# First full version of the fused hybrid mixer, conv-FFN and per-layer-embedding block, run in two sequence halves with split float32r matmuls

A Trainium2 kernel in Tile, reviewed for correctness before it was run.

## The reference

~~~python
import jax, jax.numpy as jnp
from jax import lax
import numpy as np
D_MODEL = 1024
BATCH = 1
SEQ = 2048
DEPTH = 1
HEAD_DIM = 64
D_MIX = D_MODEL
RG_WIDTH = 3 * D_MIX // 8
HG_WIDTH = 3 * D_MIX // 8
SC_WIDTH = D_MIX - RG_WIDTH - HG_WIDTH
RG_HEADS = RG_WIDTH // HEAD_DIM
HG_HEADS = HG_WIDTH // HEAD_DIM
RG_CONV = 4
SC_CONV = 3
FFN_CONV = 3
RG_C = 8.0
HG_CHUNK = 64
D_FF = 2816
PLE_DIM = 256
EPS = 1e-6
PROJ_SIZES = [RG_WIDTH, RG_WIDTH,
              HG_WIDTH, HG_WIDTH, HG_WIDTH, HG_WIDTH,
              SC_WIDTH, SC_WIDTH, SC_WIDTH]
N_PROJ = sum(PROJ_SIZES)
PROJ_SPLITS = [int(s) for s in np.cumsum(PROJ_SIZES)[:-1]]
kernel_name = 'hymba_style_rglru_hgrn2_shortconv_hybrid'
def rmsnorm(x, gain):
    xf = x.astype(jnp.float32)
    y = xf * lax.rsqrt(jnp.mean(xf * xf, axis=-1, keepdims=True) + EPS)
    return (y * gain.astype(jnp.float32)).astype(x.dtype)
def head_rmsnorm(y, gain):
    b, t, w = y.shape
    yh = y.reshape(b, t, w // HEAD_DIM, HEAD_DIM)
    yh = yh * lax.rsqrt(jnp.mean(yh * yh, axis=-1, keepdims=True) + EPS)
    return yh.reshape(b, t, w) * gain.astype(jnp.float32)
def causal_dwconv(x, w):
    k = w.shape[0]
    return lax.conv_general_dilated(
        x, w[:, None, :].astype(x.dtype), window_strides=(1,), padding=[(k - 1, 0)],
        dimension_numbers=('NWC', 'WIO', 'NWC'), feature_group_count=x.shape[-1])
def _linear_combine(c1, c2):
    a1, b1 = c1
    a2, b2 = c2
    return a1 * a2, a2 * b1 + b2
def rglru_group(u_in, gate_in, conv_w, conv_b, w_r, b_r, w_i, b_i, lam, gain):
    b, t, _ = u_in.shape
    u = (causal_dwconv(u_in, conv_w) + conv_b.astype(u_in.dtype)).astype(jnp.float32)
    uh = u.reshape(b, t, RG_HEADS, HEAD_DIM)
    r = jax.nn.sigmoid(jnp.einsum('btnd,nde->btne', uh, w_r.astype(jnp.float32))
                       + b_r.astype(jnp.float32)).reshape(b, t, RG_WIDTH)
    ig = jax.nn.sigmoid(jnp.einsum('btnd,nde->btne', uh, w_i.astype(jnp.float32))
                        + b_i.astype(jnp.float32)).reshape(b, t, RG_WIDTH)
    log_a = -RG_C * r * jax.nn.softplus(-lam.astype(jnp.float32))
    a = jnp.exp(log_a)
    beta = jnp.sqrt(-jnp.expm1(2.0 * log_a))
    _, h = lax.associative_scan(_linear_combine, (a, beta * ig * u), axis=1)
    return head_rmsnorm(h * jax.nn.gelu(gate_in.astype(jnp.float32)), gain)
def hgrn2_group(q, f_raw, v, g, lb, gain):
    b, t, _ = q.shape
    nc = t // HG_CHUNK
    qf = jax.nn.silu(q.astype(jnp.float32)) * HEAD_DIM ** -0.5
    f = lb + (1.0 - lb) * jax.nn.sigmoid(f_raw.astype(jnp.float32))
    log_f = jnp.log(f)
    k = 1.0 - f
    def to_chunks(u):
        return u.reshape(b, nc, HG_CHUNK, HG_HEADS, HEAD_DIM).transpose(1, 0, 3, 2, 4)
    mask = jnp.tril(jnp.ones((HG_CHUNK, HG_CHUNK), dtype=bool))[:, :, None]
    def step(S, inp):
        qc, kc, vc, lfc = inp
        G = jnp.cumsum(lfc, axis=2)
        o_inter = jnp.einsum('bhtk,bhkv->bhtv', qc * jnp.exp(G), S)
        diff = G[:, :, :, None, :] - G[:, :, None, :, :]
        decay = jnp.where(mask, jnp.exp(jnp.minimum(diff, 0.0)), 0.0)
        scores = jnp.einsum('bhtk,bhsk,bhtsk->bhts', qc, kc, decay)
        o_intra = jnp.einsum('bhts,bhsv->bhtv', scores, vc)
        G_last = G[:, :, -1:, :]
        S_new = (jnp.exp(G_last[:, :, 0, :])[..., None] * S
                 + jnp.einsum('bhsk,bhsv->bhkv', kc * jnp.exp(G_last - G), vc))
        return S_new, o_inter + o_intra
    S0 = jnp.zeros((b, HG_HEADS, HEAD_DIM, HEAD_DIM), jnp.float32)
    _, o = lax.scan(step, S0, (to_chunks(qf), to_chunks(k),
                               to_chunks(v.astype(jnp.float32)), to_chunks(log_f)))
    o = o.transpose(1, 0, 3, 2, 4).reshape(b, t, HG_WIDTH)
    return head_rmsnorm(o, gain) * jax.nn.silu(g.astype(jnp.float32))
def shortconv_group(bg, cg, v, conv_w, gain):
    y = bg * causal_dwconv(cg * v, conv_w)
    return head_rmsnorm(y.astype(jnp.float32), gain)
def conv_ffn(h, w_up, conv_w, w_down):
    gu = causal_dwconv(h @ w_up, conv_w)
    g, u = jnp.split(gu, 2, axis=-1)
    return (jax.nn.silu(g) * u) @ w_down
def setup_inputs(seed: int = 0) -> dict:
    key = jax.random.key(seed)
    ks = jax.random.split(key, 24)
    n = jax.random.normal
    f32 = jnp.float32
    u = jax.random.uniform(ks[10], (DEPTH, RG_WIDTH), f32, 0.9, 0.999)
    a0 = u ** (1.0 / RG_C)
    rg_lambda = jnp.log(a0) - jnp.log1p(-a0)
    return {
        'x': n(ks[0], (BATCH, SEQ, D_MODEL), f32),
        'p': n(ks[1], (DEPTH, BATCH, SEQ, PLE_DIM), f32),
        'norm_mix_gain': 1.0 + 0.02 * n(ks[2], (DEPTH, D_MODEL), f32),
        'w_in': n(ks[3], (DEPTH, D_MODEL, N_PROJ), f32) * D_MODEL ** -0.5,
        'rg_conv_w': n(ks[4], (DEPTH, RG_CONV, RG_WIDTH), f32) * RG_CONV ** -0.5,
        'rg_conv_b': 0.01 * n(ks[5], (DEPTH, RG_WIDTH), f32),
        'rg_w_r': n(ks[6], (DEPTH, RG_HEADS, HEAD_DIM, HEAD_DIM), f32) * HEAD_DIM ** -0.5,
        'rg_b_r': 0.01 * n(ks[7], (DEPTH, RG_HEADS, HEAD_DIM), f32),
        'rg_w_i': n(ks[8], (DEPTH, RG_HEADS, HEAD_DIM, HEAD_DIM), f32) * HEAD_DIM ** -0.5,
        'rg_b_i': 0.01 * n(ks[9], (DEPTH, RG_HEADS, HEAD_DIM), f32),
        'rg_lambda': rg_lambda,
        'hg_lower_bounds': 0.1 * n(ks[11], (DEPTH, HG_WIDTH), f32),
        'sc_conv_w': n(ks[12], (DEPTH, SC_CONV, SC_WIDTH), f32) * SC_CONV ** -0.5,
        'mix_out_gain': 1.0 + 0.02 * n(ks[13], (DEPTH, D_MIX), f32),
        'w_out': n(ks[14], (DEPTH, D_MIX, D_MODEL), f32) * D_MIX ** -0.5,
        'norm_ffn_gain': 1.0 + 0.02 * n(ks[15], (DEPTH, D_MODEL), f32),
        'ffn_w_up': n(ks[16], (DEPTH, D_MODEL, 2 * D_FF), f32) * D_MODEL ** -0.5,
        'ffn_conv_w': n(ks[17], (DEPTH, FFN_CONV, 2 * D_FF), f32) * FFN_CONV ** -0.5,
        'ffn_w_down': n(ks[18], (DEPTH, D_FF, D_MODEL), f32) * D_FF ** -0.5,
        'ple_w_proj': n(ks[19], (DEPTH, PLE_DIM, D_MODEL), f32) * PLE_DIM ** -0.5,
        'ple_w_gate': n(ks[20], (DEPTH, D_MODEL, D_MODEL), f32) * D_MODEL ** -0.5,
        'final_norm_gain': 1.0 + 0.02 * n(ks[21], (D_MODEL,), f32),
    }
def reference(x, p, norm_mix_gain, w_in, rg_conv_w, rg_conv_b, rg_w_r, rg_b_r, rg_w_i, rg_b_i,
              rg_lambda, hg_lower_bounds, sc_conv_w, mix_out_gain, w_out, norm_ffn_gain,
              ffn_w_up, ffn_conv_w, ffn_w_down, ple_w_proj, ple_w_gate, final_norm_gain):
    dt = x.dtype
    sm = jax.nn.softmax(hg_lower_bounds.astype(jnp.float32), axis=0)
    lower_bound = jnp.cumsum(sm, axis=0) - sm[0:1]
    for i in range(DEPTH):
        h = rmsnorm(x, norm_mix_gain[i])
        z = h @ w_in[i]
        a_u, a_gate, b_q, b_f, b_v, b_g, c_b, c_c, c_v = jnp.split(z, PROJ_SPLITS, axis=-1)
        g_a, g_b, g_c = jnp.split(mix_out_gain[i], [RG_WIDTH, RG_WIDTH + HG_WIDTH])
        y_a = rglru_group(a_u, a_gate, rg_conv_w[i], rg_conv_b[i], rg_w_r[i], rg_b_r[i],
                          rg_w_i[i], rg_b_i[i], rg_lambda[i], g_a)
        y_b = hgrn2_group(b_q, b_f, b_v, b_g, lower_bound[i], g_b)
        y_c = shortconv_group(c_b, c_c, c_v, sc_conv_w[i], g_c)
        y = jnp.concatenate([y_a, y_b, y_c], axis=-1).astype(dt)
        x = x + y @ w_out[i]
        x = x + conv_ffn(rmsnorm(x, norm_ffn_gain[i]), ffn_w_up[i], ffn_conv_w[i], ffn_w_down[i])
        gate = jax.nn.sigmoid((x @ ple_w_gate[i]).astype(jnp.float32))
        x = x + (gate * (p[i] @ ple_w_proj[i]).astype(jnp.float32)).astype(dt)
    return rmsnorm(x, final_norm_gain)
_drawn_inputs = setup_inputs
def setup_inputs(seed=0):
    import zlib
    import numpy as np
    out = dict(_drawn_inputs(seed))
    spreads = {}
    factors = {'rg_b_r': 23.712,
     'rg_b_i': 8.0,
     'mix_out_gain': 4.031,
     'norm_ffn_gain': 5.063,
     'final_norm_gain': 7.536}
    for name, (base, spread) in spreads.items():
        noise = np.random.default_rng([zlib.crc32(name.encode()), seed]).standard_normal(out[name].shape)
        drawn = base * np.exp(spread * noise) if base else spread * noise
        out[name] = __import__('jax').numpy.asarray(drawn.astype(out[name].dtype))
    for name, factor in factors.items():
        out[name] = (out[name] * factor).astype(out[name].dtype)
    return out
~~~

## The kernel

A first version; none has passed the check yet.

The kernel computes the whole block in a channels-on-partitions layout, in two halves of 1024 tokens, carrying conv tails, the RG-LRU state and the HGRN2 state between halves. Large projections use a three-product hi/lo float32r split to stay close to fp32. HGRN2 replaces the pairwise decay tensor with six doubling levels: Q and K absorb block products of f, and masked score pieces are merged into one `acc` tile per c, which holds both heads. Norms use small matmuls for cross-partition sums and broadcasts, and Tile supplies all the ordering.

~~~python
from contextlib import ExitStack
import numpy as np
import concourse.bass as bass
import concourse.tile as tile
from concourse import mybir
from concourse._compat import with_exitstack
F32 = mybir.dt.float32
F32R = mybir.dt.float32r
I32 = mybir.dt.int32
AF = mybir.ActivationFunctionType
ALU = mybir.AluOpType
AX = mybir.AxisListType
P = 128
SEQ = 2048
NH = 2
TH = SEQ // NH
CH = 512
NC = TH // CH
D = 1024
KD = D // P
DFF = 2816
NJ = DFF // P
PLE = 256
NP = PLE // P
EPS = 1e-6
C = 64
NL = 6
JG = 4
VCOLS = [("g1", 8), ("g2", 8), ("g3", 8), ("gm", 8), ("rcw", 12), ("rcb", 3), ("rbr", 3), ("rbi", 3),
         ("lam", 3), ("hlb", 3), ("scw", 6), ("fcw", 132)]
VOFF = {}
NV = 0
for _n, _w in VCOLS:
    VOFF[_n] = NV
    NV += _w
KIDENT, KONES, KBLK = 0, 128, 256
NK = 384
@with_exitstack
def trunk(ctx, tc, xT, pT, w_in, w_out, w_up, w_down, w_pp, w_pg, wr_bd, wi_bd, vecs, consts, masks, out):
    nc = tc.nc
    cp = ctx.enter_context(tc.tile_pool(name="cp", bufs=1))
    wp = ctx.enter_context(tc.tile_pool(name="wp", bufs=3))
    hp = ctx.enter_context(tc.tile_pool(name="hp", bufs=NC * KD))
    xp = ctx.enter_context(tc.tile_pool(name="xp", bufs=KD))
    tp = ctx.enter_context(tc.tile_pool(name="tp", bufs=9))
    sp = ctx.enter_context(tc.tile_pool(name="sp", bufs=4))
    mm = ctx.enter_context(tc.tile_pool(name="mm", bufs=3, space=bass.MemoryType.PSUM))
    sm = ctx.enter_context(tc.tile_pool(name="sm", bufs=2, space=bass.MemoryType.PSUM))
    ACT = nc.scalar.activation
    TT = nc.vector.tensor_tensor
    TS = nc.vector.tensor_scalar
    STT = nc.vector.scalar_tensor_tensor
    MUL, ADD, SUB = ALU.mult, ALU.add, ALU.subtract
    MM = nc.tensor.matmul
    uid = [0]
    def nm(s):
        uid[0] += 1
        return f"{s}_{uid[0]}"
    def t4(n=TH, dt=F32):
        return tp.tile([P, n], dt, tag="t4", name=nm("t4"))
    def t2(n=CH):
        return sp.tile([P, n], F32, tag="t2", name=nm("t2"))
    def ps2(n=TH):
        return mm.tile([P, n], F32, tag="mm", name=nm("ps2"))
    def ps1(n=CH):
        return sm.tile([P, n], F32, tag="sm", name=nm("ps1"))
    kt = cp.tile([P, NK], F32, name="kt")
    nc.sync.dma_start(kt, consts)
    ident = kt[:, KIDENT : KIDENT + P]
    onecol = kt[:, KONES : KONES + 1]
    blk = kt[:, KBLK : KBLK + P]
    vt = cp.tile([P, NV], F32, name="vt")
    nc.sync.dma_start(vt, vecs)
    def vec(name, i):
        o = VOFF[name] + i
        return vt[:, o : o + 1]
    epsc = cp.tile([P, 1], F32, name="epsc")
    nc.vector.memset(epsc, EPS)
    def load_w(src, n=D):
        raw = wp.tile([P, D], F32, tag="wr", name=nm("wr"), bufs=3)
        dst = raw[:, :n]
        if len(src.shape) == 3:
            dst = dst.rearrange("p (a b) -> p a b", b=src.shape[2])
        nc.sync.dma_start(dst, src)
        w = wp.tile([P, 2, D], F32R, tag="wh", name=nm("wh"), bufs=3)
        ACT(w[:, 0, :n], raw[:, :n], AF.Copy)
        TT(w[:, 1, :n], raw[:, :n], w[:, 0, :n].bitcast(F32), op=SUB)
        return w
    def mm3(ps, terms):
        n = len(terms)
        for i, (wh, wl, rh, rl) in enumerate(terms):
            MM(ps, wh, rh, start=(i == 0), stop=False)
            MM(ps, wh, rl, start=False, stop=False)
            MM(ps, wl, rh, start=False, stop=(i == n - 1))
    def wslice(w, k):
        return w[:, 0, k * P : (k + 1) * P], w[:, 1, k * P : (k + 1) * P]
    def proj(ps, w, hs):
        mm3(ps, [(*wslice(w, k), hs[k][:, 0, :], hs[k][:, 1, :]) for k in range(len(hs))])
    def split_h(src):
        t = hp.tile([P, 2, CH], F32R, tag="h", name=nm("h"))
        ACT(t[:, 0, :], src, AF.Copy)
        TT(t[:, 1, :], src, t[:, 0, :].bitcast(F32), op=SUB)
        return t
    def norm_bcast(srcs):
        acc = None
        for s in srcs:
            sq = t2()
            ACT(sq, s, AF.Square)
            if acc is None:
                acc = sq
            else:
                TT(acc, acc, sq, op=ADD)
        pm = ps1(4)
        for t in range(4):
            MM(pm[:, t : t + 1], acc[:, t * P : (t + 1) * P], onecol, start=True, stop=True)
        v = sp.tile([P, 16], F32, tag="tiny", name=nm("v"), bufs=2)
        m, r, s, u = (v[:, 4 * i : 4 * i + 4] for i in range(4))
        TS(m, pm, 1.0 / D, EPS, op0=MUL, op1=ADD)
        ACT(s, m, AF.Sqrt)
        nc.vector.reciprocal(r, s)
        TT(u, r, r, op=MUL)
        TT(u, u, m, op=MUL)
        TS(u, u, -0.5, 1.5, op0=MUL, op1=ADD)
        TT(r, r, u, op=MUL)
        pr = ps1()
        for t in range(4):
            MM(pr[:, t * P : (t + 1) * P], r[:, t : t + 1].to_broadcast([P, P]), ident, start=True, stop=True)
        return pr
    def head_norm(y, gain, scale=1.0):
        sq = t4()
        ACT(sq, y, AF.Square, scale=scale)
        pm = ps2()
        for c in range(NC):
            MM(pm[:, c * CH : (c + 1) * CH], blk, sq[:, c * CH : (c + 1) * CH], start=True, stop=True)
        ACT(sq, pm, AF.Ln, bias=epsc)
        ACT(sq, sq, AF.Exp, scale=-0.5)
        STT(y, y, gain, sq, op0=MUL, op1=MUL)
    ms = cp.tile([P, 64], F32, name="ms")
    nc.vector.memset(ms, 0.0)
    lam = vt[:, VOFF["lam"] : VOFF["lam"] + 3]
    c_neg, c_y, c_s, c_s2, c_p, nc8, pc8 = (ms[:, 3 * i : 3 * i + 3] for i in range(7))
    TS(c_neg, lam, -1.0, None, op0=MUL)
    TT(c_y, lam, c_neg, op=ALU.min)
    ACT(c_y, c_y, AF.Exp)
    TS(c_s, c_y, 2.0, None, op0=ADD)
    nc.vector.reciprocal(c_s2, c_s)
    TT(c_s, c_y, c_s2, op=MUL)
    TT(c_s2, c_s, c_s, op=MUL)
    nc.vector.memset(c_p, 1.0 / 17)
    for i in (15, 13, 11, 9, 7, 5, 3, 1):
        TT(c_p, c_p, c_s2, op=MUL)
        TS(c_p, c_p, 1.0 / i, None, op0=ADD)
    TT(c_p, c_p, c_s, op=MUL)
    TS(c_neg, c_neg, 0.0, None, op0=ALU.max)
    STT(c_p, c_p, 2.0, c_neg, op0=MUL, op1=ADD)
    TS(pc8, c_p, 8.0, None, op0=MUL)
    TS(nc8, c_p, -8.0, None, op0=MUL)
    lbw, lbs, hlb, hom = (ms[:, 24 + 3 * i : 27 + 3 * i] for i in range(4))
    hl = vt[:, VOFF["hlb"] : VOFF["hlb"] + 3]
    TT(lbw, hl, hl, op=SUB)
    ACT(lbw, lbw, AF.Exp)
    nc.vector.reciprocal(lbs, lbw)
    TT(lbw, lbw, lbs, op=MUL)
    TT(hlb, lbw, lbw, op=SUB)
    TS(hom, hlb, -1.0, 1.0, op0=MUL, op1=ADD)
    g8 = ms[:, 40:43]
    TS(g8, vt[:, VOFF["gm"] + 3 : VOFF["gm"] + 6], 0.125, None, op0=MUL)
    rgw = cp.tile([P, 2, 3, P], F32, name="rgw")
    nc.scalar.dma_start(rgw[:, 0], wr_bd)
    nc.scalar.dma_start(rgw[:, 1], wi_bd)
    mk = cp.tile([P, NL, C], I32, name="mk")
    nc.scalar.dma_start(mk, masks)
    utail = cp.tile([P, 3, 3], F32, name="utail")
    ctail = cp.tile([P, 2, 2], F32, name="ctail")
    ftail = cp.tile([P, 2 * NJ, 2], F32, name="ftail")
    hcar = cp.tile([P, 3], F32, name="hcar")
    scar = cp.tile([P, 3, C], F32, name="scar")
    nc.vector.memset(hcar, 0.0)
    nc.vector.memset(scar, 0.0)
    def conv(dst, src, taps, bias, tail, first, last):
        n = len(taps)
        if bias is None:
            ACT(dst, src, AF.Copy, scale=taps[0])
        else:
            ACT(dst, src, AF.Identity, scale=taps[0], bias=bias)
        for d in range(1, n):
            STT(dst[:, d:TH], src[:, 0 : TH - d], taps[d], dst[:, d:TH], op0=MUL, op1=ADD)
            if not first:
                STT(dst[:, 0:d], tail[:, n - 1 - d : n - 1], taps[d], dst[:, 0:d], op0=MUL, op1=ADD)
        if not last:
            nc.vector.tensor_copy(tail, src[:, TH - n + 1 : TH])
    for hf in range(NH):
        first, last = hf == 0, hf == NH - 1
        T0 = hf * TH
        h = [[None] * KD for _ in range(NC)]
        for c in range(NC):
            cs = slice(T0 + c * CH, T0 + (c + 1) * CH)
            def stream():
                for k in range(KD):
                    s = t2()
                    nc.scalar.dma_start(s, xT[k, :, cs])
                    yield s
            pr = norm_bcast(stream())
            for k in range(KD):
                s = t2()
                nc.scalar.dma_start(s, xT[k, :, cs])
                STT(s, s, vec("g1", k), pr, op0=MUL, op1=MUL)
                h[c][k] = split_h(s)
        def in_proj(m):
            w = load_w(w_in[m].rearrange("p k c -> p (k c)"))
            ps = ps2()
            for c in range(NC):
                proj(ps[:, c * CH : (c + 1) * CH], w, h[c])
            return ps
        mx = tc.alloc_tile_pool(name=f"mx{hf}", bufs=1)
        accs, qzs = [], []
        for i in range(NC):
            t = mx.tile([P, 8, P], F32, name=nm("acc"))
            nc.gpsimd.memset(t, 0.0)
            accs.append(t)
        for i in range(2):
            t = mx.tile([P, 8, 2, C], F32, name=nm("qz"))
            nc.gpsimd.memset(t, 0.0)
            qzs.append(t)
        y = [None] * KD
        def ytile():
            return xp.tile([P, TH], F32, tag="x", name=nm("y"))
        for j in range(3):
            ps = in_proj(9 + j)
            f = t4()
            ACT(f, ps, AF.Sigmoid)
            TS(f, f, hom[:, j : j + 1], hlb[:, j : j + 1], op0=MUL, op1=ADD)
            K = t4()
            TS(K, f, -1.0, 1.0, op0=MUL, op1=ADD)
            ps = in_proj(6 + j)
            Q = t4()
            ACT(Q, ps, AF.Silu)
            dv = t4()
            TT(dv, Q, K, op=MUL)
            TT(Q, Q, f, op=MUL)
            ps = in_proj(12 + j)
            v = t4()
            ACT(v, ps, AF.Copy)
            ps = in_proj(15 + j)
            sg = ytile()
            ACT(sg, ps, AF.Silu)
            T = t4()
            tl = [f]
            o = 0
            for l in range(NL):
                n = TH >> (l + 1)
                src = tl[-1].rearrange("p (n two) -> p n two", two=2)
                dst = T[:, o : o + n]
                TT(dst, src[:, :, 0], src[:, :, 1], op=MUL)
                tl.append(dst)
                o += n
            pd = ps2()
            for c in range(NC):
                MM(pd[:, c * CH : (c + 1) * CH], blk, dv[:, c * CH : (c + 1) * CH], start=True, stop=True)
            STT(dv, v, 64.0, pd, op0=MUL, op1=MUL)
            for l in range(NL):
                hb = 1 << l
                nb = C // (2 * hb) * 2
                n = TH // (2 * hb)
                qz = qzs[l % 2]
                Kv = K.rearrange("p (n two h) -> p n two h", two=2, h=hb)
                Qv = Q.rearrange("p (n two h) -> p n two h", two=2, h=hb)
                for hd in range(2):
                    rows = slice(hd * C, (hd + 1) * C)
                    ACT(qz[rows, :, hd, :].rearrange("p a (n h) -> p a n h", h=hb),
                        Q[rows, :].rearrange("p (a n two h) -> p a n two h", a=8, two=2, h=hb)[:, :, :, 1, :], AF.Copy)
                for c in range(NC):
                    pl = ps1()
                    for t in range(4):
                        tk = c * CH + t * P
                        MM(pl[:, t * P : (t + 1) * P], K[:, tk : tk + P], qz[:, c * 4 + t].rearrange("p a b -> p (a b)"),
                           start=True, stop=True)
                    av = accs[c].rearrange("p a (n two h) -> p a n two h", two=2, h=hb)[:, :, :, 1, :]
                    mv = mk[:, l, :].rearrange("p (n h) -> p n h", h=hb)[:, None, :, :].to_broadcast([P, 8, C // hb, hb])
                    nc.vector.copy_predicated(av, mv, pl.rearrange("p (a n h) -> p a n h", a=8, h=hb))
                Tv = tl[l].rearrange("p (n two) -> p n two", two=2)
                TT(Qv[:, :, 1, :], Qv[:, :, 1, :], Tv[:, :, 0:1].to_broadcast([P, n, hb]), op=MUL)
                TT(Kv[:, :, 0, :], Kv[:, :, 0, :], Tv[:, :, 1:2].to_broadcast([P, n, hb]), op=MUL)
            def ucol(n):
                return slice((n % 2) * CH + (n // 2) * C, (n % 2) * CH + (n // 2 + 1) * C)
            yt = ytile()
            prevS = scar[:, j, :]
            for c in range(NC):
                vT, kT = t2(), t2()
                for src, dst in ((v, vT), (K, kT)):
                    pt = ps1()
                    for t in range(4):
                        tk = c * CH + t * P
                        nc.tensor.transpose(pt[:, t * P : (t + 1) * P], src[:, tk : tk + P], ident)
                    ACT(dst, pt, AF.Copy)
                pi = ps1()
                for t in range(4):
                    for hd in range(2):
                        MM(pi[hd * C : (hd + 1) * C, t * P : (t + 1) * P], vT[:, t * P + hd * C : t * P + (hd + 1) * C],
                           accs[c][:, t * 2 + hd, :], start=True, stop=True)
                cs = slice(c * CH, (c + 1) * CH)
                TT(yt[:, cs], dv[:, cs], pi, op=ADD)
                pu = ps2()
                for n in range(8):
                    t, rows = n // 2, slice((n % 2) * C, (n % 2) * C + C)
                    for hd in range(2):
                        cols = slice(t * P + hd * C, t * P + (hd + 1) * C)
                        MM(pu[hd * C : (hd + 1) * C, ucol(n)], kT[rows, cols], vT[rows, cols],
                           start=True, stop=True)
                S = mx.tile([P, 8, C], F32, tag="S", name=nm("S"), bufs=2)
                po = ps1()
                for n in range(8):
                    for hd in range(2):
                        rows = slice(hd * C, (hd + 1) * C)
                        MM(po[rows, n * C : (n + 1) * C], prevS[rows, :],
                           Q[rows, c * CH + n * C : c * CH + (n + 1) * C], start=True, stop=True)
                    tn = tl[NL][:, c * 8 + n : c * 8 + n + 1]
                    STT(S[:, n, :], prevS, tn, pu[:, ucol(n)], op0=MUL, op1=ADD)
                    prevS = S[:, n, :]
                TT(yt[:, cs], yt[:, cs], po, op=ADD)
            if not last:
                nc.vector.tensor_copy(scar[:, j, :], prevS)
            head_norm(yt, g8[:, j : j + 1], 0.125)
            TT(yt, yt, sg, op=MUL)
            y[3 + j] = yt
        for j in range(3):
            ps = in_proj(j)
            u = t4()
            conv(u, ps, [vec("rcw", j * 4 + 3 - d) for d in range(4)], vec("rcb", j), utail[:, j, :], first, last)
            gates = []
            for gi, bname in ((0, "rbr"), (1, "rbi")):
                pg = ps2()
                for c in range(NC):
                    MM(pg[:, c * CH : (c + 1) * CH], rgw[:, gi, j, :], u[:, c * CH : (c + 1) * CH], start=True, stop=True)
                g = t4()
                ACT(g, pg, AF.Sigmoid, bias=vec(bname, j))
                gates.append(g)
            r, ig = gates
            TT(u, u, ig, op=MUL)
            a = t4()
            ACT(a, r, AF.Exp, scale=nc8[:, j : j + 1])
            ACT(r, r, AF.Tanh, scale=pc8[:, j : j + 1])
            ACT(ig, a, AF.Square)
            STT(r, ig, 1.0, r, op0=ADD, op1=MUL)
            ACT(r, r, AF.Sqrt)
            TT(u, u, r, op=MUL)
            yt = ytile()
            nc.vector.tensor_tensor_scan(yt, a, u, 0.0 if first else hcar[:, j : j + 1], op0=MUL, op1=ADD)
            if not last:
                nc.vector.tensor_copy(hcar[:, j : j + 1], yt[:, TH - 1 : TH])
            ps = in_proj(3 + j)
            ACT(a, ps, AF.Gelu_apprx_tanh)
            TT(yt, yt, a, op=MUL)
            head_norm(yt, vec("gm", j))
            y[j] = yt
        for j in range(2):
            ps = in_proj(20 + j)
            cc = t4()
            ACT(cc, ps, AF.Copy)
            ps = in_proj(22 + j)
            TT(cc, cc, ps, op=MUL)
            yt = ytile()
            conv(yt, cc, [vec("scw", j * 3 + 2 - d) for d in range(3)], None, ctail[:, j, :], first, last)
            ps = in_proj(18 + j)
            TT(yt, yt, ps, op=MUL)
            head_norm(yt, vec("gm", 6 + j))
            y[6 + j] = yt
        ys = [[None] * KD for _ in range(NC)]
        for k in [3, 4, 5, 0, 1, 2, 6, 7]:
            for c in range(NC):
                ys[c][k] = split_h(y[k][:, c * CH : (c + 1) * CH])
        x = [None] * KD
        order = [3, 4, 5, 0, 1, 2, 6, 7]
        for c in range(NC):
            cs = slice(c * CH, (c + 1) * CH)
            for m in range(KD):
                w = load_w(w_out[m].rearrange("p k c -> p (k c)"))
                ps = ps2(CH)
                mm3(ps, [(*wslice(w, k), ys[c][k][:, 0, :], ys[c][k][:, 1, :]) for k in order])
                xr = t2()
                nc.scalar.dma_start(xr, xT[m, :, T0 + c * CH : T0 + (c + 1) * CH])
                if c == 0:
                    x[m] = xp.tile([P, TH], F32, tag="x", name=nm("x"))
                TT(x[m][:, cs], xr, ps, op=ADD)
            pr = norm_bcast([x[m][:, cs] for m in range(KD)])
            for k in range(KD):
                s = t2()
                STT(s, x[k][:, cs], vec("g2", k), pr, op0=MUL, op1=MUL)
                h[c][k] = split_h(s)
        mx.release()
        ff = tc.alloc_tile_pool(name=f"ff{hf}", bufs=5)
        for j0 in range(0, NJ, JG):
            js = list(range(j0, min(j0 + JG, NJ)))
            acts = []
            for j in js:
                gu = []
                for m in (j, NJ + j):
                    w = load_w(w_up[m].rearrange("p k c -> p (k c)"))
                    ps = ps2()
                    for c in range(NC):
                        proj(ps[:, c * CH : (c + 1) * CH], w, h[c])
                    t = t4()
                    conv(t, ps, [vec("fcw", m * 3 + 2 - d) for d in range(3)], None, ftail[:, m, :], first, last)
                    gu.append(t)
                g, u = gu
                ACT(g, g, AF.Silu)
                TT(g, g, u, op=MUL)
                hi = t4(dt=F32R)
                lo = ff.tile([P, TH], F32R, tag="alo", name=nm("alo"))
                ACT(hi, g, AF.Copy)
                TT(lo, g, hi.bitcast(F32), op=SUB)
                acts.append((hi, lo))
            n = len(js)
            for m0 in range(0, KD, 2):
                w = load_w(w_down[m0 : m0 + 2, :, j0 : j0 + n, :].rearrange("m p j c -> p m (j c)"), 2 * n * P)
                for mi in range(2):
                    for c in range(NC):
                        cs = slice(c * CH, (c + 1) * CH)
                        ps = ps1()
                        mm3(ps, [(*wslice(w, mi * n + i), acts[i][0][:, cs], acts[i][1][:, cs]) for i in range(n)])
                        TT(x[m0 + mi][:, cs], x[m0 + mi][:, cs], ps, op=ADD)
        ff.release()
        pws = []
        for i in range(2):
            raw = wp.tile([P, D], F32, tag="wr", name=nm("wr"), bufs=3)
            nc.sync.dma_start(raw.rearrange("p (m a) -> p m a", m=4), w_pp[4 * i : 4 * i + 4].rearrange("m p k c -> p m (k c)"))
            hi, lo = t4(dt=F32R), t4(dt=F32R)
            ACT(hi, raw, AF.Copy)
            TT(lo, raw, hi.bitcast(F32), op=SUB)
            pws.append((hi, lo))
        for c in range(NC):
            cs = slice(c * CH, (c + 1) * CH)
            gs = slice(T0 + c * CH, T0 + (c + 1) * CH)
            praw, phi, plo = t4(), t4(dt=F32R), t4(dt=F32R)
            nc.scalar.dma_start(praw.rearrange("p (k t) -> p k t", k=NP), pT[:, :, gs].rearrange("k p t -> p k t"))
            ACT(phi, praw, AF.Copy)
            TT(plo, praw, phi.bitcast(F32), op=SUB)
            xs = [split_h(x[k][:, cs]) for k in range(KD)]
            for m in range(KD):
                pp = ps1()
                hi, lo = pws[m // 4]
                mm3(pp, [(hi[:, ((m % 4) * NP + k) * P : ((m % 4) * NP + k + 1) * P],
                          lo[:, ((m % 4) * NP + k) * P : ((m % 4) * NP + k + 1) * P],
                          phi[:, k * CH : (k + 1) * CH], plo[:, k * CH : (k + 1) * CH]) for k in range(NP)])
                w = load_w(w_pg[m].rearrange("p k c -> p (k c)"))
                ps = ps2(CH)
                proj(ps, w, xs)
                g = t2()
                ACT(g, ps, AF.Sigmoid)
                TT(g, g, pp, op=MUL)
                TT(x[m][:, cs], x[m][:, cs], g, op=ADD)
            pr = norm_bcast([x[m][:, cs] for m in range(KD)])
            for m in range(KD):
                s = t2()
                STT(s, x[m][:, cs], vec("g3", m), pr, op0=MUL, op1=MUL)
                nc.gpsimd.dma_start(out[m, :, gs], s)
def _tiles(w, nk):
    k, m = w.shape
    return np.ascontiguousarray(w.reshape(nk, P, m // P, P).transpose(2, 1, 0, 3))
def _cols(v):
    return v.reshape(-1, P).T
def _consts():
    k = np.zeros((P, NK), np.float32)
    k[:, KIDENT : KIDENT + P] = np.eye(P)
    k[:, KONES : KONES + P] = 1.0
    for i in range(2):
        k[i * 64 : i * 64 + 64, KBLK + i * 64 : KBLK + i * 64 + 64] = 1.0 / 64
    s = np.arange(P)[:, None]
    mk = np.zeros((P, NL, C), np.int32)
    for l in range(NL):
        hb = 1 << l
        i = np.arange(C)[None, :]
        t = (i // hb) * 2 * hb + hb + i % hb
        mk[:, l, :] = (s // (2 * hb) == t // (2 * hb)) & (s % (2 * hb) < hb)
    return k, mk
def kernel(**inputs):
    import concourse.bacc as _bacc
    from concourse.bass_utils import run_bass_kernel_spmd as _run
    a = {k: np.asarray(v) for k, v in inputs.items()}
    def blockdiag(w):
        o = np.zeros((P, 3, P), np.float32)
        for i in range(6):
            r = (i % 2) * 64
            o[r : r + 64, i // 2, r : r + 64] = w[0, i]
        return o
    def taps(w):
        n, c = w.shape
        return w.reshape(n, c // P, P).transpose(2, 1, 0).reshape(P, -1)
    parts = {
        "g1": _cols(a["norm_mix_gain"][0]), "g2": _cols(a["norm_ffn_gain"][0]), "g3": _cols(a["final_norm_gain"]),
        "gm": _cols(a["mix_out_gain"][0]), "rcw": taps(a["rg_conv_w"][0]), "rcb": _cols(a["rg_conv_b"][0]),
        "rbr": _cols(a["rg_b_r"][0].reshape(-1)), "rbi": _cols(a["rg_b_i"][0].reshape(-1)),
        "lam": _cols(a["rg_lambda"][0]), "hlb": _cols(a["hg_lower_bounds"][0]), "scw": taps(a["sc_conv_w"][0]),
        "fcw": taps(a["ffn_conv_w"][0]),
    }
    consts, masks = _consts()
    arrs = [
        ("xT", np.ascontiguousarray(a["x"][0].T).reshape(KD, P, SEQ)),
        ("pT", np.ascontiguousarray(a["p"][0, 0].T).reshape(NP, P, SEQ)),
        ("w_in", _tiles(a["w_in"][0], KD)),
        ("w_out", _tiles(a["w_out"][0], KD)),
        ("w_up", _tiles(a["ffn_w_up"][0], KD)),
        ("w_down", _tiles(a["ffn_w_down"][0], NJ)),
        ("w_pp", _tiles(a["ple_w_proj"][0], NP)),
        ("w_pg", _tiles(a["ple_w_gate"][0], KD)),
        ("wr_bd", blockdiag(a["rg_w_r"])),
        ("wi_bd", blockdiag(a["rg_w_i"])),
        ("vecs", np.ascontiguousarray(np.concatenate([parts[n] for n, _ in VCOLS], 1))),
        ("consts", consts),
        ("masks", masks),
    ]
    nc = _bacc.Bacc("TRN2", target_bir_lowering=False, num_devices=1)
    arrays, args = {}, []
    for n, v in arrs:
        arrays["in_" + n] = v
        args.append(nc.dram_tensor("in_" + n, v.shape, mybir.dt.from_np(v.dtype), kind="ExternalInput").ap())
    args.append(nc.dram_tensor("out_y", (KD, P, SEQ), F32, kind="ExternalOutput").ap())
    with tile.TileContext(nc) as tc:
        trunk(tc, *args)
    r = _run(nc, [arrays], core_ids=[0])
    o = r.results[0]["out_y"]
    return np.ascontiguousarray(o.reshape(D, SEQ).T).reshape(1, SEQ, D)
~~~

## The check

The check is the build for the chip, then a run in the instruction-level simulator with its race detector on. The run must end, and the outputs must be finite and agree with the reference within bounds. The ways it can end:

A. it passes
B. a data race: two accesses to the same memory (SBUF, PSUM or DRAM) that nothing orders, a PSUM bank conflict among them
C. a semaphore race: a wait that different increments can meet, or an increment or clear that is not ordered with a wait and can change what the wait sees
D. deadlock or hang: instructions wait on each other for ever, whether the build finds the cycle, the simulator stops, or the run times out
E. NaN or inf turns up in an output or on the way
F. wrong values: finite, but they differ from the reference by more than the check allows
G. a read of memory that was never written or still holds another tile's data, or an access out of bounds
H. the build refuses the kernel: no space, an operand or instruction that the hardware rules do not allow, or a check of the builder such as low-precision accumulation
I. the chip stops the program with an error

## The review, before the run

**SBUF space.** Bytes per partition:
- `cp` takes about 8.5 K.
- `wp` takes 3·4096 + 3·8192 = 36,864.
- `hp` takes 16·4096 = 65,536.
- `xp` takes 32,768 and `tp` takes 9·4096 = 36,864.
- `sp` takes about 8,320.
- `mx` takes 2·4096 + 2·4096 + 2·2048 = 20,480. `ff` takes 5·4096 = 20,480 and is allocated only after `mx.release()`.

The total is about 209,300. The Trainium skill's SBUF page leaves about 208 KiB (212,992) usable, so it fits with roughly 3.6 KB spare. The `acc` and `qz` tiles carry unique names, so with `bufs=1` each should get its own slot. If they shared a tag, the build would deadlock.

**PSUM space.** `mm` is 3 × 2 banks and `sm` is 2 × 1 bank, which is exactly 8.

**Slot liveness, in code order.**
- `t4`: HGRN2 holds f, K, Q, dv, v, T and the norm's `sq`, which is 7. The FFN holds 4 hi plus g and u, with room for the next group. PLE holds 4 + 3 = 7. The limit is 9.
- `x`: eight y tiles, with each `sg` dead before the later ones are needed. Every y is split into `ys` before the first `x[m]` write.
- `h`: `ys` fills all 16 slots after the last `in_proj`. `h[0]` reuses slots freed once all eight m products of c=0 are done.
- `t2`: acc, s and sq make 3 of 4.
- `sm`: `pm` then `pr`, or `pp`, or `pi` then `po`, never more than 2.
- `S`: `prevS` crosses c, and two buffers suffice.

No cycle found.

**PSUM groups.** Long accumulations are each alone in a bank: `ps[:, c * CH : (c + 1) * CH]` is one bank per c. Packed groups (`pm`, `pr`, `pl`, `pi`, `po`, `pu`) are all `start=True, stop=True` on disjoint columns or different partition halves, so cleared bits do no harm. In `pu`, odd and even n use different row tiles, and `ucol` sends them to different banks. In `po`, tiles (0,0) and (64,64) share a bank but write different quadrants. The skill's PSUM page measures TensorE row-tile collisions per bank × quadrant, so this is allowed.

**HGRN2 algebra.**
- At level 0, Q = q·f and K = k. Each level multiplies right-half Q by the left product and left-half K by the right product.
- After `NL` = 6 levels, Q holds exp(G) and K holds exp(G_last − G).
- T needs 512 + … + 16 = 1008 of 1024 columns.
- Each pair s<t within a 64-chunk falls in exactly one level's mask. The diagonal stays zero and enters through `dv` (64 × the block mean).
- `qz` is zeroed, and only plane hd on the rows of hd is written, so heads do not mix.
- The missing 1/8 is restored by `scale=0.125` and `g8`.

**RG-LRU.** 1 − e^(−2x) is formed as tanh(x)(1 + e^(−2x)). softplus uses the atanh series, and lam is large enough for it to be accurate. `ig` is consumed before it is overwritten. `hcar` is saved before yt is multiplied by the gelu.

**Convs.** Tap index `n-1-d` and `tail[:, n - 1 - d : n - 1]` match causal padding. Tails are written in half 0 and read only in half 1.

**Layouts.** The `w_in` indices (0, 3, 6, 9, 12, 15, 18, 20, 22) match the split order. The `w_down` slice gives `mi * n + i`. The last group has n=2 and reads only the 512 columns written. The argument order matches `trunk`.

**Uninitialised reads.** `accs`, `qzs`, `scar`, `hcar` and `ms` are memset. `po` and `pi` are completely written. `pu` is read only at `ucol`.

**Dtypes.** Every float32r operand is produced by ACT or DVE writing float32r, never by DMA. No VectorE instruction takes two PSUM inputs, and GpSimd touches only SBUF. Dropping lo·lo costs about fp32 rounding.

**Numerics.** All HGRN2 decays are products of f ≤ 1. Ln sees at least EPS, and Sqrt sees nonnegative input.

**Least trusted.** The SBUF margin comes first. After it come the builder's view of `copy_predicated` with a broadcast int32 mask and three free dimensions, and the 64×64 fp32 tile positions.

Chances: A 0.64, B 0.04, C 0.01, D 0.06, E 0.03, F 0.07, G 0.03, H 0.11, I 0.01.

Forecast: A

## The result

The version passed the check.

## Why

The run shows that the kernel builds, ends, raises no race and agrees with the reference. Only this one run is shown, with no earlier try and no run with a part left out. So the reasons below come from reading the code, and every altered form of the code described below is not run.

**Slots.** The build accepted the pools, so SBUF and PSUM space and slot order are settled for this builder. The exact SBUF margin is not shown. `accs` and `qzs` need four tiles alive together from a pool with `bufs=1`, and each is made with its own name, as in `name=nm("acc")`. Had the two `acc` tiles shared one slot, the code order would be: memset of the first, memset of the second, then the level loop. The second memset would wait for the first tile's release. That release lies after uses of `accs[0]` in later trips of j, which need `pl` slots that only copies into `accs[1]` can free.

**Score levels.** At each level the code copies Q into `qz` and runs the score matmuls. Only then does it update `Qv[:, :, 1, :]` and `Kv[:, :, 0, :]`. Tile orders these write-after-read pairs from the tile accesses. Moving the two updates above the copy would put a whole-block product into that level's scores too early.

`accs` is not cleared between the three trips of j. That is safe because the masks do not depend on j, so each trip overwrites the same positions and the rest stay zero. Writing `qz` on all partitions instead of `rows` would add the other head's channels to every score.

**State update.** `ucol` sends even n to the first bank of `pu` and odd n to the second. Even n uses the lower 64 contraction rows and odd n the upper 64, so row tiles never share a bank there. A plain `n * C` column would put both row tiles into the same bank and quadrants.

**Accumulation.** `mm3` sets `start=(i == 0)` only on the first product, and each long group has a bank to itself. The groups packed side by side in one bank each finish in one matmul, so cleared written-bits cost them nothing.

**Carried state.** `hcar` is copied from `yt[:, TH - 1 : TH]` before `TT(yt, yt, a, op=MUL)` applies the gate. Below that line it would carry a gated value into the second half. `TT(u, u, ig, op=MUL)` stands before `ACT(ig, a, AF.Square)` overwrites `ig`. The conv tails are not memset, but `if not first:` keeps half 0 from reading them.

**Numbers.** The factor 1 − a² is formed as `tanh` times (1 + a²), so no subtraction cancels when a is near 1. `norm_bcast` corrects its Sqrt-and-reciprocal result with one Newton step on the same `m`, which already includes EPS. The HGRN2 decays are products of values of f, none above 1, so they need no exponent of a difference.

**Not settled.** The size of the final error, the check's bounds and the precision that float32r keeps in the simulator are not shown. The pass shows that the hi/lo split is accurate enough for this check in the simulator. It does not show that the split was needed.

## On a chip

A simulator pass leaves open how the chip treats the diagonal tiles of `po`, where (0,0) and (64,64) write different quadrants of one bank. The Trainium skill's page "PSUM — Partial Sum Buffer" measures the row-tile error per bank and quadrant, but also quotes a vendor guide that forbids different row tiles in the same bank at once; this exact pair is not among its cases. Whether the chip's table-based activations and its float32r products stay within the bounds is not run, and the bounds are not shown.

## The review in hindsight

The forecast was right. What decided it was counting live tiles per tag in code order against each pool's `bufs`, together with tracing the six levels far enough to see that each pair s<t within a 64-token chunk falls in exactly one mask.

Three steps were thinner than they read. "Dropping lo·lo costs about fp32 rounding" assumes a precision for float32r that nothing shown gives; the pass supports only that the error was small enough.

"The skill's PSUM page measures TensorE row-tile collisions per bank × quadrant, so this is allowed" leaves out the same page's vendor sentence at bank level. The diagonal pair in `po` was therefore likely rather than proved.

The RG-LRU check also never compared `AF.Gelu_apprx_tanh` with the reference's `jax.nn.gelu(gate_in.astype(jnp.float32))`, whose form depends on that function's default. The values agreed within the bounds, but an F forecast should have weighed it.

The SBUF margin, ranked least trusted, was computed as fitting, and the build agreed.

## What to carry to other kernels

When a kernel fills SBUF and all eight PSUM banks, list for each tag the tiles alive at once in code order and compare the count with `bufs`, including tiles that need a slot of their own in a pool with one buffer. Where matmuls use less than the full contraction, check row tile, bank and quadrant together for every pair that can be in flight. For tiles updated in place or kept across trips, find the last reader of the old value and confirm that it stands above the overwrite. For state carried to a later part, confirm that the save stands above any later change to the tile.
